# A change to a kernel

A Trainium2 kernel in Tile. Each change is traced through the code before it is run; then its result is given, and at the end why.

## The inputs

From the reference program:

~~~python
D_MODEL = 1024
BATCH = 1
SEQ = 4096
DEPTH = 1
D_MIX = D_MODEL
SWA_WIDTH = D_MIX // 2
SWA_HEAD_DIM = 64
SWA_Q_HEADS = SWA_WIDTH // SWA_HEAD_DIM
SWA_KV_HEADS = 2
SWA_GROUP = SWA_Q_HEADS // SWA_KV_HEADS
WINDOW = 128
BLOCK = 128
ROPE_THETA = 500000.0
ROT_DIM = SWA_HEAD_DIM // 4
GLA_WIDTH = D_MIX - SWA_WIDTH
GLA_HEADS = 4
GLA_DK = GLA_WIDTH // 2 // GLA_HEADS
GLA_DV = GLA_WIDTH // GLA_HEADS
GLA_RANK = 16
GLA_TAU = 16.0
GLA_CHUNK = 64
IN_SPLITS = (
    SWA_Q_HEADS * SWA_HEAD_DIM,
    SWA_KV_HEADS * SWA_HEAD_DIM,
    SWA_KV_HEADS * SWA_HEAD_DIM,
    SWA_WIDTH,
    GLA_HEADS * GLA_DK,
    GLA_HEADS * GLA_DK,
    GLA_HEADS * GLA_DV,
    GLA_WIDTH,
    GLA_RANK,
)
D_IN_PROJ = sum(IN_SPLITS)
EPS = 1e-5
ALPHA = (2 * DEPTH) ** 0.25
BETA = (8 * DEPTH) ** -0.25
kernel_name = 'hymba_swa_sink_gla_deepnorm'
_first_inputs = setup_inputs
_narrow_inputs = setup_inputs
~~~

The reference program's inputs, by name, type and shape:

~~~text
x: float32 [1, 4096, 1024]
positions: int32 [1, 4096]
w_in: float32 [1, 1024, 2832]
gla_w_gate_up: float32 [1, 16, 256]
gla_b_gate: float32 [1, 256]
attn_sinks: float32 [1, 8]
gla_norm_w: float32 [1, 128]
w_out: float32 [1, 1024, 1024]
ln_g: float32 [1, 1024]
ln_b: float32 [1, 1024]
~~~

## The kernel

This version passes the check below.

~~~python
import math
from contextlib import ExitStack
import numpy as np
import concourse.bass as bass
from concourse import mybir
from concourse._compat import with_exitstack
F32 = mybir.dt.float32
F32R = mybir.dt.float32r
I32 = mybir.dt.int32
U32 = mybir.dt.uint32
AF = mybir.ActivationFunctionType
ALU = mybir.AluOpType
AX = mybir.AxisListType
PSUM = bass.MemoryType.PSUM
DRAM = bass.MemoryType.DRAM
P = 128
D = 1024
NK = D // P
HALF = 8
THETA = 500000.0
EPS = 1e-5
ALPHA = 2.0 ** 0.25
NEG = -3.0e38
TWO_PI = 2.0 * math.pi
C1 = 6.28125
C2 = 8.0 * 2.4187564849853515625e-4
C3 = TWO_PI - C1 - C2
MAGIC = 12582912.0
INV_FREQ = [
    float(v)
    for v in (THETA ** (-np.arange(HALF, dtype=np.float64) / HALF)).astype(np.float32)
]
WA = 512 + 256 + 512
WB = 272 + 256 + 512 + 512
K_ID = 0
K_CUM = 128
K_IND = 256
K_CAUS = 258
K_END = 386
@with_exitstack
def layer_kernel(
    ctx: ExitStack,
    tc,
    xt: bass.AP,
    xn: bass.AP,
    pos: bass.AP,
    w_a: bass.AP,
    w_b: bass.AP,
    w_o: bass.AP,
    w_up: bass.AP,
    b_up: bass.AP,
    sinks: bass.AP,
    norm_w: bass.AP,
    ln_g: bass.AP,
    ln_b: bass.AP,
    cst: bass.AP,
    out: bass.AP,
):
    nc = tc.nc
    NB = xt.shape[0]
    act, dve, pool, pe, sp = nc.scalar, nc.vector, nc.gpsimd, nc.tensor, nc.sync
    cp = ctx.enter_context(tc.tile_pool(name="cp", bufs=1))
    wp = ctx.enter_context(tc.tile_pool(name="wp", bufs=1))
    xp = ctx.enter_context(tc.tile_pool(name="xp", bufs=1))
    xw = ctx.enter_context(tc.tile_pool(name="xw", bufs=2))
    ps = ctx.enter_context(tc.tile_pool(name="ps", bufs=2, space=PSUM))
    dr = ctx.enter_context(tc.tile_pool(name="dr", bufs=1, space=DRAM))
    def after(ins, earlier):
        tc.add_manual_dep(
            ins,
            earlier.name,
            mybir.DependencyInfo(mybir.DependencyClass.NoSync, mybir.DependencyReason.DATA),
            reason="table",
        )
    def bank(tag, name):
        return ps.tile([P, 512], F32, tag=tag, name=name)
    mixd = [
        [dr.tile([P, 4, P], F32, tag=f"mx{n}_{h}", name=f"mx{n}_{h}") for h in range(2)]
        for n in range(NB)
    ]
    sumd = [dr.tile([2, 256], F32, tag=f"sm{n}", name=f"sd{n}") for n in range(NB)]
    def split(hdst, ldst, src, heng, leng):
        if heng is act:
            act.copy(hdst, src)
        elif heng is pool:
            pool.tensor_scalar(hdst, src, 1.0, 1.0, ALU.mult, ALU.mult)
        else:
            heng.tensor_copy(hdst, src)
        leng.tensor_tensor(ldst, src, hdst, ALU.subtract)
    def load_chunk(ws, src, k, c0, n, slot, width):
        raw = ws.tile([P, n], F32, tag=f"wraw{n}", name=f"wraw{slot}_{k}")
        sp.dma_start(raw, src[k, :, c0 : c0 + n])
        h = wp.tile([P, width], F32R, tag=f"wh{slot}_{k}", name=f"wh{slot}_{k}")[:, :n]
        l = wp.tile([P, width], F32R, tag=f"wl{slot}_{k}", name=f"wl{slot}_{k}")[:, :n]
        return h, l, raw
    def load_group(wr, src, c0, n, slot, width, early=False):
        hs, ls = [], []
        for k in range(NK):
            raw = wr.tile([P, 512], F32, tag="wraw", name=f"wraw{slot}_{k}")
            sp.dma_start(raw[:, :n], src[k, :, c0 : c0 + n])
            h = wp.tile([P, width], F32R, tag=f"wh{slot}_{k}", name=f"wh{slot}_{k}")
            l = wp.tile([P, width], F32R, tag=f"wl{slot}_{k}", name=f"wl{slot}_{k}")
            split(h[:, :n], l[:, :n], raw[:, :n], act, dve if early or k % 2 == 0 else pool)
            hs.append(h)
            ls.append(l)
        return hs, ls
    def load_halves(wr, src, c0, slot):
        hs, ls = ([wp.tile([P, 512], F32R, tag=f"w{t}{slot}_{k}", name=f"w{t}{slot}_{k}") for k in range(NK)] for t in "hl")
        for i in range(2):
            c = slice(256 * i, 256 * i + 256)
            for k in range(0, NK, 2):
                raw = wr.tile([P, 512], F32, tag="wraw", name=f"wraw{slot}_{k}_{i}")
                for j in range(2):
                    r = raw[:, 256 * j : 256 * j + 256]
                    sp.dma_start(r, src[k + j, :, c0 + 256 * i : c0 + 256 * i + 256])
                    split(hs[k + j][:, c], ls[k + j][:, c], r, act, dve)
        return hs, ls
    xq = xp.tile([P, 4, 2, NK, P], F32R, tag="xq", name="xq")
    def rows_of(n, places=4):
        return xq[:, n % places, 0], xq[:, n % places, 1]
    def fetch_x(n):
        raws = []
        for q in range(2):
            raws.append(xw.tile([P, 4, P], F32, tag="xraw", name=f"xraw{n}_{q}"))
            sp.dma_start(raws[q], xt[n][:, 4 * q : 4 * q + 4])
        return raws
    def split_x(n, raws, heng, leng, places=4):
        h, l = rows_of(n, places)
        for q in range(2):
            s = slice(4 * q, 4 * q + 4)
            split(h[:, s], l[:, s], raws[q], heng, leng)
            yield h, l
    def load_x(n, heng, leng, places):
        for x in split_x(n, fetch_x(n), heng, leng, places):
            pass
        return x
    def project(dst, x, wg, n, k0=0, k1=NK):
        hs, ls = wg
        for k in range(k0, k1):
            a, b = x[0][:, k, :], x[1][:, k, :]
            pe.matmul(dst[:, :n], a, hs[k][:, :n], start=(k == 0), stop=False)
            pe.matmul(dst[:, :n], a, ls[k][:, :n], start=False, stop=False)
            pe.matmul(dst[:, :n], b, hs[k][:, :n], start=False, stop=(k == NK - 1))
    def project_turned(dst, x, wg, cols, k0=0, k1=NK):
        hs, ls = wg
        for k in range(k0, k1):
            a, b = (x[:, :, i, k, :] for i in range(2))
            for i, c in enumerate(cols):
                o = dst[:, 256 * i : 256 * i + 256]
                c = slice(c * P, (c + 1) * P)
                pe.matmul(o, hs[k][:, c], a, start=(k == 0 and i == 0), stop=False)
                pe.matmul(o, hs[k][:, c], b, start=False, stop=False)
                pe.matmul(o, ls[k][:, c], a, start=False, stop=(k == NK - 1 and i == 1))
    with ExitStack() as pa:
        e1 = pa.enter_context(tc.tile_pool(name="e1", bufs=1))
        wr = pa.enter_context(tc.tile_pool(name="wra", bufs=3))
        with ExitStack() as pstart:
            ws = pstart.enter_context(tc.tile_pool(name="wrs", bufs=8))
            wz = pstart.enter_context(tc.tile_pool(name="wz", bufs=1))
            zero = wz.tile([P, 512], F32, tag="zero", name="zero")
            warm = wz.tile([P, 512], F32R, tag="warm", name="warm")
            dve.memset(zero, 0.0)
            dve.tensor_copy(warm, zero)
            pw = bank("c", "warm")
            for i in range(11):
                pe.matmul(pw, warm[:, :P], warm, start=(i == 0), stop=(i == 10))
            raws, xs = [], []
            for m in range(2):
                xs.append(rows_of(m))
            w = []
            for c in range(4):
                s = slice(2 * c, 2 * c + 2)
                for m in range(2):
                    raws.append(ws.tile([P, 2, P], F32, tag="xr2", name=f"xraw{m}_{c}"))
                    sp.dma_start(raws[-1], xt[m][:, s])
                    w.append(load_chunk(ws, w_a, 2 * c + m, 0, 512, 0, 512))
            w += [load_chunk(ws, w_a, k, 512, 256, 1, 272) for k in range(NK)]
            posi = wz.tile([P, NB], I32, tag="posi", name="posi")
            sp.dma_start(posi, pos)
            for c in range(4):
                s = slice(2 * c, 2 * c + 2)
                for m in range(2):
                    split(xs[m][0][:, s], xs[m][1][:, s], raws[2 * c + m], act, dve)
                    split(*w[2 * c + m], act, dve)
            for h, l, raw in w[8:16]:
                split(h, l, raw, act, dve)
            posf = wz.tile([P, NB], F32, tag="posf", name="posf")
            dve.tensor_copy(posf, posi)
            freq = wz.tile([P, HALF], F32, tag="freq", name="freq")
            for i, f in enumerate(INV_FREQ):
                pool.memset(freq[:, i : i + 1], f)
            cosT = e1.tile([P, NB, 2, HALF], F32, tag="cosT", name="cosT")
            sinT = e1.tile([P, NB, 2, HALF], F32, tag="sinT", name="sinT")
            ang = wz.tile([P, NB, HALF], F32, tag="ang", name="ang")
            t1 = wz.tile([P, NB, HALF], F32, tag="t1", name="t1")
            dve.tensor_tensor(
                ang,
                posf.unsqueeze(2).to_broadcast([P, NB, HALF]),
                freq.unsqueeze(1).to_broadcast([P, NB, HALF]),
                ALU.mult,
            )
            dve.tensor_scalar(t1, ang, 1.0 / TWO_PI, MAGIC, ALU.mult, ALU.add)
            dve.tensor_scalar(t1, t1, MAGIC, None, ALU.subtract)
            for c in (C1, C2, C3):
                dve.scalar_tensor_tensor(ang, t1, -c, ang, ALU.mult, ALU.add)
            dve.tensor_scalar(ang, ang, math.pi, -math.pi, ALU.min, ALU.max)
            dve.scalar_tensor_tensor(t1, ang, -1.0, ang, ALU.mult, ALU.max)
            dve.tensor_scalar(t1, t1, -1.0, math.pi / 2, ALU.mult, ALU.add)
            for r in range(2):
                act.activation(sinT[:, :, r, :], ang, AF.Sin)
                act.activation(cosT[:, :, r, :], t1, AF.Sin)
            wq, wkv = (([h for h, _, _ in w[i : i + 8]], [l for _, l, _ in w[i : i + 8]]) for i in (0, 8))
        e2 = pa.enter_context(tc.tile_pool(name="e2", bufs=2))
        a1 = pa.enter_context(tc.tile_pool(name="a1", bufs=1))
        a2 = pa.enter_context(tc.tile_pool(name="a2", bufs=2))
        a4 = pa.enter_context(tc.tile_pool(name="a4", bufs=4))
        cs = cp.tile([P, K_END], F32, tag="cs", name="cs")
        sp.dma_start(cs, cst[:, :K_END])
        ident = cs[:, K_ID : K_ID + P]
        cum = cp.tile([P, P], F32R, tag="cum", name="cum")
        act.copy(cum, cs[:, K_CUM : K_CUM + P])
        caus = cs[:, K_CAUS : K_CAUS + P].bitcast(U32)
        snk = a1.tile([P, 8], F32, tag="snk", name="snk")
        nsnk = a1.tile([P, 8], F32, tag="nsnk", name="nsnk")
        sp.dma_start(snk, sinks.partition_broadcast(P))
        dve.tensor_scalar(nsnk, snk, -1.0, None, ALU.mult)
        upt = e1.tile([P, P], F32, tag="upt", name="upt")
        dve.tensor_tensor(upt, cs[:, K_CAUS : K_CAUS + P], ident, ALU.subtract)
        upper = upt.bitcast(U32)
        neg = e1.tile([P, 1], F32, tag="neg", name="neg")
        pool.memset(neg, NEG)
        wur = cp.tile([P, 256], F32, tag="wur", name="wur")
        pool.memset(wur, 0.0)
        for i in range(4):
            sp.dma_start(wur[32 * i : 32 * i + 16, :], w_up)
            if i % 2 == 0:
                sp.dma_start(wur[32 * i + 16 : 32 * i + 17, :], b_up)
        wuh = cp.tile([P, 256], F32R, tag="wuh", name="wuh")
        act.copy(wuh, wur)
        dve.tensor_tensor(wuh[64:, :], wur[64:, :], wuh[64:, :], ALU.subtract)
        nrm = cp.tile([P, P], F32, tag="nrm", name="nrm")
        sp.dma_start(nrm, norm_w.partition_broadcast(P))
        r4 = [cp.tile([P, 4, 32], F32R, tag=f"r4{i}", name=f"r4{i}") for i in range(2)]
        for i in range(2):
            pool.memset(r4[i].bitcast(F32), 0.0)
            pool.memset(r4[i][:, 0:4:2, 16:17].bitcast(F32), 1.0)
        kd = e1.tile([P, 2, 2, 4, P], F32R, tag="kd", name="kd")
        pool.memset(kd[:, :, :, 3, :].bitcast(F32), 0.0)
        v0 = a4.tile([P, 2, P], F32R, tag="vv", name="vz")
        pool.memset(v0.bitcast(F32), 0.0)
        vvs = {-1: v0}
        tanh = [None]
        def swapped(n):
            return n % 4 < (n - 1) % 4
        def a_q(n, pq):
            qk = e2.tile([P, 10, 64], F32, tag="qk", name=f"qk{n}")
            act.copy(qk[:, :8, :].rearrange("p h d -> p (h d)"), pq)
            return qk
        def a_kv(n, pkv, qk):
            act.copy(qk[:, 8:, :].rearrange("p h d -> p (h d)"), pkv[:, :P])
            cosb = cosT[:, n].rearrange("p a b -> p (a b)").unsqueeze(1).to_broadcast([P, 10, 16])
            sinb = sinT[:, n].rearrange("p a b -> p (a b)").unsqueeze(1).to_broadcast([P, 10, 16])
            ra = e1.tile([P, 10, 16], F32, tag="ra", name=f"ra{n}")
            rb = e1.tile([P, 10, 16], F32, tag="rb", name=f"rb{n}")
            dve.tensor_tensor(ra, qk[:, :, 0:16], cosb, ALU.mult)
            dve.tensor_tensor(rb, qk[:, :, 0:16], sinb, ALU.mult)
            dve.tensor_tensor(qk[:, :, 0:8], ra[:, :, 0:8], rb[:, :, 8:16], ALU.subtract)
            dve.tensor_tensor(qk[:, :, 8:16], ra[:, :, 8:16], rb[:, :, 0:8], ALU.add)
            kk = e2.tile([P, 2, 2, 64], F32, tag="kk", name=f"kk{n}")
            dve.tensor_copy(kk, qk[:, 8:, :].unsqueeze(2).to_broadcast([P, 2, 2, 64]))
            vv = a4.tile([P, 2, P], F32R, tag="vv", name=f"vv{n}")
            vs = vv.rearrange("p a (b d) -> p (a b) d", b=2)
            vin = pkv[:, P : 2 * P].rearrange("p (a d) -> p a d", a=2)
            act.copy(vs[:, 0:4:3, :], vin)
            dve.tensor_tensor(vs[:, 1:3, :], vin, vs[:, 0:4:3, :], ALU.subtract)
            vvs[n] = vv
            return kk
        def a_turn_k(n, kk):
            cur = n % 4
            tk = bank("tp", f"tk{n}")
            for kv in range(2):
                pe.transpose(tk[:, kv * P : (kv + 1) * P], kk[:, kv].rearrange("p a d -> p (a d)"), ident)
            tkv = tk[:, : 2 * P].rearrange("p (a s) -> p a s", a=2)
            act.copy(kd[:, :, 0, cur, :], tkv)
            dve.tensor_tensor(kd[:, :, 1, cur, :], tkv, kd[:, :, 0, cur, :], ALU.subtract)
        def a_turn_q(n, qk):
            tq = bank("tp", f"tq{n}")
            for j in range(4):
                pe.transpose(
                    tq[:, j * P : (j + 1) * P],
                    qk[:, 2 * j : 2 * j + 2, :].rearrange("p h d -> p (h d)"),
                    ident,
                )
            qs = e1.tile([P, 8, P], F32R, tag="qs", name=f"qs{n}")
            tqv = tq.rearrange("p (j s) -> p j s", j=4)
            act.copy(qs[:64, :4, :], tqv[:64])
            dve.tensor_tensor(qs[64:, :4, :], tqv[:64], qs[:64, :4, :], ALU.subtract)
            act.copy(qs[:64, 4:, :], tqv[64:])
            dve.tensor_tensor(qs[64:, 4:, :], tqv[64:], qs[:64, 4:, :], ALU.subtract)
            return qs
        sgs = {}
        def a_gate(n, pg):
            if n % 2 == 0:
                sgs[n] = sgs[n + 1] = a2.tile([P, 4, 2, P], F32, tag="sg", name=f"sg{n}")
            sg = sgs[n][:, 2 * (n % 2) : 2 * (n % 2) + 2].rearrange("p j m s -> p (j m s)")
            tanh[0] = act.activation(sg, pg, AF.Tanh, scale=0.5)
            dve.scalar_tensor_tensor(sg, sg, 1.0, pg, ALU.add, ALU.mult)
        def a_scores(n, qs):
            cur, prv = n % 4, (n - 1) % 4
            lo, hi = min(cur, prv), max(cur, prv)
            ci = 0 if swapped(n) else 1
            mx = a2.tile([P, 8], F32, tag="mx", name=f"mx{n}")
            ngm = a2.tile([P, 8], F32, tag="ngm", name=f"ngm{n}")
            den = a2.tile([P, 8], F32, tag="den", name=f"den{n}")
            es = a2.tile([P, 8], F32, tag="es", name=f"es{n}")
            rec = a2.tile([P, 8], F32, tag="rec", name=f"rec{n}")
            upb = upper.unsqueeze(1).to_broadcast([P, 2, P])
            pn = []
            for g in range(2):
                gs = slice(4 * g, 4 * g + 4)
                sc = []
                for h2 in range(2):
                    psc = bank("cd"[g], f"psc{n}_{g}_{h2}")
                    for e in range(2):
                        h = 4 * g + 2 * h2 + e
                        o = psc[:, e * 256 : (e + 1) * 256]
                        for hl in range(2):
                            pe.matmul(
                                o,
                                qs[:, h, :],
                                kd[:, g, hl, lo : hi + 1 : hi - lo, :],
                                start=(hl == 0),
                                stop=(hl == 1),
                            )
                    v = psc.rearrange("p (e b s) -> p e b s", e=2, b=2)
                    dve.copy_predicated(v[:, :, ci, :], upb, neg.unsqueeze(2).to_broadcast([P, 2, P]) if n == 0 else v[:, :, 1 - ci, :])
                    h = 4 * g + 2 * h2
                    dve.tensor_reduce(mx[:, h : h + 2], v[:, :, ci, :], axis=AX.X, op=ALU.max)
                    sc += [v[:, e, ci, :] for e in range(2)]
                    if h2 == 0:
                        yield
                dve.scalar_tensor_tensor(ngm[:, gs], mx[:, gs], -0.125, nsnk[:, gs], ALU.mult, ALU.min)
                dve.tensor_tensor(es[:, gs], ngm[:, gs], snk[:, gs], ALU.add)
                pr = a2.tile([P, 4, P], F32, tag="pr", name=f"pr{n}_{g}")
                for i in range(4):
                    h = 4 * g + i
                    act.activation(
                        pr[:, i], sc[i], AF.Exp, bias=ngm[:, h : h + 1], scale=0.125, accum_out=den[:, h : h + 1]
                    )
                act.activation(es[:, gs], es[:, gs], AF.Exp)
                dve.tensor_tensor(den[:, gs], den[:, gs], es[:, gs], ALU.add)
                dve.reciprocal(rec[:, gs], den[:, gs])
                dve.tensor_tensor(pr, pr, rec[:, gs].unsqueeze(2).to_broadcast([P, 4, P]), ALU.mult)
                pn.append(pr)
                yield pn
        def a_out(n, pn):
            att = a1.tile([P, 512], F32, tag="att", name=f"att{n}")
            tmp = a1.tile([P, 512], F32, tag="tmp", name=f"tmp{n}")
            pos_ = [bank("d", f"po{n}_{g}") for g in range(2)]
            parts = {}
            def turn(g):
                pt = bank("tp", f"pt{n}_{g}")
                for i in range(4):
                    pe.transpose(pt[:, i * P : (i + 1) * P], pn[g][:, i], ident)
                hl = a2.tile([P, 2, 4, P], F32, tag="hl", name=f"hl{n}_{g}")
                ptv = pt.rearrange("p (h s) -> p h s", h=4)
                hr = hl[:, 0].bitcast(F32R)
                act.copy(hr, ptv)
                dve.tensor_tensor(hl[:, 1].bitcast(F32R), ptv, hr, ALU.subtract)
                for i in range(2):
                    for b in range(2):
                        sg_ = 1 - 2 * b
                        o = a1.tile([P, 4, P], F32R, tag=f"p{b}{i}", name=f"p{b}{i}_{n}_{g}")
                        pool.affine_select(
                            o,
                            hl[:, i],
                            [[0, 4], [sg_, P]],
                            ALU.is_gt if b else ALU.is_ge,
                            0.0,
                            base=0,
                            channel_multiplier=-sg_,
                        )
                        parts[g, b, i] = o
            def mul(g):
                po = pos_[g]
                for i in range(2):
                    for b in range(2):
                        pe.matmul(
                            po,
                            vvs[n - b][:, g, :],
                            parts.pop((g, b, i)).rearrange("p h s -> p (h s)"),
                            start=(b == 0 and i == 0),
                            stop=(b == 1 and i == 1),
                        )
                m, c = (slice(0, 64), slice(64, 128)) if g == 0 else (slice(64, 128), slice(0, 64))
                act.copy(tmp[m], po[c])
                dve.tensor_tensor(att[m], po[m], tmp[m], ALU.add)
            turn(0)
            yield
            turn(1)
            yield
            mul(0)
            yield
            mul(1)
            yield
            dve.scalar_tensor_tensor(
                att.rearrange("p (j s) -> p j s", j=4),
                att.rearrange("p (j s) -> p j s", j=4),
                0.5,
                sgs[n][:, :, n % 2, :],
                ALU.mult,
                ALU.mult,
            )
            sp.dma_start(mixd[n][0].rearrange("p a s -> p (a s)"), att)
            yield
        scores, wb, qks, kks = None, {}, {}, {}
        for n in range(NB):
            last = n == NB - 1
            raws = fetch_x(n + 2) if 0 < n < NB - 2 else None
            both = n in (0, NB - 2)
            group = [n, n + 1] if both else [] if n in (1, NB - 1) else [n]
            pqs = [bank("pj", f"pq{m}") for m in group]
            for i in range(4):
                for m, pq in zip(group, pqs):
                    project(pq, xs[m], wq, 512, 2 * i, 2 * i + 2)
                if scores:
                    pn = next(scores)
            for m, pq in zip(group, pqs):
                qks[m] = a_q(m, pq)
            if n == NB - 2:
                wb["v"] = load_group(wr, w_b, 528, 512, 0, 512)
            for m in group:
                pkv = bank("tp" if n == 0 else "pj", f"pkv{m}")
                project(pkv, xs[m], wkv, 256)
                kks[m] = a_kv(m, pkv, qks[m])
            if n == 0:
                wg = load_halves(wr, w_a, 768, 2)
                raws = fetch_x(2)
            if n == NB - 2:
                wb["q"] = load_group(wr, w_b, 0, 272, 1, 272)
            if n == 2:
                wb["k"] = load_group(wr, w_b, 272, 256, 3, 256)
            po = a_out(n - 1, pn) if n > 0 else iter(())
            pg = bank("pj", f"pg{n}")
            next(po, None)
            parts = split_x(n + 2, raws, pool, dve) if raws else iter(())
            cols = (0, 1) if n % 2 == 0 else (2, 3)
            xpair = xq[:, n // 2 % 2 * 2 : n // 2 % 2 * 2 + 2]
            project_turned(pg, xpair, wg, cols, 0, 3)
            next(po, None)
            project_turned(pg, xpair, wg, cols, 3, 6)
            next(po, None)
            next(parts, None)
            a_turn_k(n, kks[n])
            project_turned(pg, xpair, wg, cols, 6, 7)
            qs = a_turn_q(n, qks[n])
            xs.extend(parts)
            project_turned(pg, xpair, wg, cols, 7, 8)
            next(po, None)
            if last:
                bx_next = load_x(0, pool, dve, 2)
                wb["g"] = load_group(wr, w_b, 1040, 512, 2, 512)
            a_gate(n, pg)
            next(po, None)
            scores = a_scores(n, qs)
        for pn in scores:
            pass
        for _ in a_out(NB - 1, pn):
            pass
    table = act.preload_act_table_set("natural_log_exp_and_others")
    after(table.ins, tanh[0].ins)
    def log_(dst, src, **kw):
        after(act.activation(dst, src, AF.Ln, **kw).ins, table.ins)
    with ExitStack() as pb:
        wr = pb.enter_context(tc.tile_pool(name="wrb", bufs=3))
        f1 = pb.enter_context(tc.tile_pool(name="f1", bufs=1))
        f2 = pb.enter_context(tc.tile_pool(name="f2", bufs=2))
        b1 = pb.enter_context(tc.tile_pool(name="b1", bufs=1))
        b2 = pb.enter_context(tc.tile_pool(name="b2", bufs=2))
        am = [b1.tile([P, 4, P], F32, tag=f"am{i}", name=f"am{i}") for i in range(2)]
        diag = [
            [xq[:, 2 + i, t // 2, 4 * (t % 2) : 4 * (t % 2) + 4].rearrange("p (j a) s -> p j a s", j=2) for i in range(2)]
            for t in range(4)
        ]
        qbh, qbl, sbh, sbl = diag
        for i in range(2):
            for t in (qbh, qbl, sbh, sbl):
                pool.memset(t[i].bitcast(F32), 0.0)
            pool.memset(am[i], 0.0)
        causb = caus.unsqueeze(1).to_broadcast([P, 4, P])
        B = [dict() for _ in range(NB)]
        def b_qr(n, pq):
            rin = pq[:, 256:272].unsqueeze(1).to_broadcast([P, 2, 16])
            act.copy(r4[n % 2][:, 0:4:2, :16], rin)
            dve.tensor_tensor(r4[n % 2][:, 1:4:2, :16], rin, r4[n % 2][:, 0:4:2, :16], ALU.subtract)
            q = f1.tile([P, 256], F32, tag="q", name=f"bqs{n}")
            act.mul(q, pq[:, :256], 0.125)
            B[n]["q"] = q
        def b_turn_r(n):
            tr = bank("tp", f"tr{n}")
            pe.transpose(tr[:, :P], r4[n % 2].rearrange("p a b -> p (a b)").bitcast(F32), ident)
            rT = f2.tile([P, P], F32R, tag="rT", name=f"rT{n}")
            act.copy(rT, tr[:, :P])
            B[n]["rT"] = rT
        def b_decay(n):
            pz = bank("d", f"pz{n}")
            pe.matmul(pz[:, :256], B[n]["rT"], wuh, start=True, stop=True)
            la = f1.tile([P, 256], F32, tag="la", name=f"la{n}")
            lt = f1.tile([P, 256], F32, tag="lt", name=f"lt{n}")
            act.activation(lt, pz[:, :256], AF.Abs)
            act.activation(lt, lt, AF.Exp, scale=-1.0)
            log_(lt, lt, bias=1.0)
            dve.scalar_tensor_tensor(la, pz[:, :256], 0.0, lt, ALU.min, ALU.subtract)
            B[n]["raw"] = la
            lah = f2.tile([P, 256], F32R, tag="lah", name=f"lah{n}")
            lal = f2.tile([P, 256], F32R, tag="lal", name=f"lal{n}")
            split(lah, lal, la, act, dve)
            B[n]["la"] = lah, lal
        def b_sums(n):
            lah, lal = B[n]["la"]
            pc = bank("d", f"pc{n}")
            pe.matmul(pc[:, :256], cum[:, :P], lah, start=True, stop=False)
            pe.matmul(pc[:, :256], cum[:, :P], lal, start=False, stop=True)
            r0 = f1.tile([P, 256], F32, tag="r0", name=f"r0{n}")
            r1 = f1.tile([P, 256], F32, tag="r1", name=f"r1{n}")
            dve.tensor_tensor(r0[0:32], B[n]["raw"][0:32], pc[0:32, :256], ALU.subtract)
            act.copy(r1[96:], pc[96:, :256])
            sp.dma_start(sumd[n][0:1, :], r0[0:1, :])
            sp.dma_start(sumd[n][1:2, :], r1[127:128, :])
            sm = b2.tile([P, 2, 2], F32, tag="sm", name=f"sm{n}")
            with nc.allow_non_contiguous_dma(reason="one row to one column"):
                sp.dma_start(sm, sumd[n].rearrange("r (j p) -> p r j", p=P))
            B[n]["sm"] = sm
            ee = f1.tile([P, 256], F32, tag="ee", name=f"ee{n}")
            ff = f1.tile([P, 256], F32, tag="ff", name=f"ff{n}")
            act.activation(ff, pc[:, :256], AF.Exp, scale=-1.0 / 16.0)
            act.activation(ee, pc[:, :256], AF.Exp, scale=1.0 / 16.0)
            B[n]["ff"] = ff
            qp = f1.tile([P, 256], F32, tag="qp", name=f"qp{n}")
            pool.tensor_tensor(qp, B[n]["q"], ee, ALU.mult)
            B[n]["qp"] = qp
        def b_state(n):
            if n == 0:
                return
            st, e = B[n - 1]["tot"], n % 2
            dd = b2.tile([P, 2], F32, tag="dd", name=f"dd{n}")
            dve.tensor_tensor(dd, B[n]["sm"][:, 0, :], B[n - 1]["sm"][:, 1, :], ALU.add)
            act.activation(dd, dd, AF.Exp, scale=1.0 / 16.0)
            B[n]["dd"] = dd
            s_new = b2.tile([P, 2, P], F32, tag="st", name=f"st{n}")
            for j in range(2):
                dve.tensor_scalar(s_new[:, j, :], st[:, j, :], B[n]["dd"][:, j : j + 1], None, ALU.mult)
            B[n]["st"] = s_new
            for a in range(2):
                rows = slice(64 * a, 64 * a + 64)
                act.copy(sbh[e][rows, :, a, :], s_new[rows])
                pool.tensor_tensor(
                    sbl[e][rows, :, a, :], s_new[rows], sbh[e][rows, :, a, :], ALU.subtract
                )
        def b_k(n, pk):
            kp = f1.tile([P, 256], F32, tag="kp", name=f"kp{n}")
            dve.tensor_tensor(kp, pk[:, :256], B[n]["ff"], ALU.mult)
            B[n]["kp"] = kp
        def b_turn(n):
            kp, qp, e = B[n]["kp"], B[n]["qp"], n % 2
            tp = bank("tp", f"tb{n}")
            for j in range(2):
                pe.transpose(tp[:, j * P : (j + 1) * P], qp[:, j * P : (j + 1) * P], ident)
            for j in range(2):
                pe.transpose(tp[:, (2 + j) * P : (3 + j) * P], kp[:, j * P : (j + 1) * P], ident)
            th = b2.tile([P, 4, P], F32R, tag="th", name=f"bth{n}")
            tl = b2.tile([P, 4, P], F32R, tag="tl", name=f"btl{n}")
            split(th, tl, tp.rearrange("p (a s) -> p a s", a=4), act, dve)
            for a in range(2):
                rows = slice(64 * a, 64 * a + 64)
                act.copy(qbh[e][rows, :, a, :], th[rows, :2, :])
                dve.tensor_copy(qbl[e][rows, :, a, :], tl[rows, :2, :])
            kph = b2.tile([P, 256], F32R, tag="kph", name=f"kph{n}")
            kpl = b2.tile([P, 256], F32R, tag="kpl", name=f"kpl{n}")
            split(kph, kpl, kp, act, pool)
            B[n]["t"], B[n]["kh"] = (th, tl), (kph, kpl)
        def b_attn(n):
            e = n % 2
            th, tl = B[n]["t"]
            pat = bank("c", f"pat{n}")
            for j in range(2):
                o = pat[:, j * 256 : (j + 1) * 256]
                qh_ = qbh[e][:, j].rearrange("p a s -> p (a s)")
                ql_ = qbl[e][:, j].rearrange("p a s -> p (a s)")
                pe.matmul(o, th[:, 2 + j, :], qh_, start=True, stop=False)
                pe.matmul(o, th[:, 2 + j, :], ql_, start=False, stop=False)
                pe.matmul(o, tl[:, 2 + j, :], qh_, start=False, stop=True)
            dve.copy_predicated(am[e], causb, pat.rearrange("p (h s) -> p h s", h=4))
            ah = b1.tile([P, 4, P], F32R, tag="ah", name=f"ah{n}")
            al = b1.tile([P, 4, P], F32R, tag="al", name=f"al{n}")
            split(ah, al, am[e], act, dve)
            B[n]["a"] = ah, al
        def b_update(n):
            kph, kpl = B[n]["kh"]
            vv = B[n]["v"]
            pu = bank("d", f"pu{n}")
            for j in range(2):
                o = pu[:, j * 256 : (j + 1) * 256]
                js = slice(j * P, (j + 1) * P)
                vh, vl = (vv[:, 2 * j : 2 * j + 2, i, :] for i in range(2))
                pe.matmul(o, kph[:, js], vh, start=True, stop=False)
                pe.matmul(o, kph[:, js], vl, start=False, stop=False)
                pe.matmul(o, kpl[:, js], vh, start=False, stop=True)
            tot = b2.tile([P, 2, P], F32, tag="tot", name=f"tot{n}")
            puv = pu.rearrange("p (j a v) -> p j a v", j=2, a=2)
            for a in range(2):
                rows = slice(64 * a, 64 * a + 64)
                if n > 0:
                    dve.tensor_tensor(tot[rows], puv[rows, :, a, :], B[n]["st"][rows], ALU.add)
                else:
                    dve.tensor_copy(tot[rows], puv[rows, :, a, :])
            B[n]["tot"] = tot
        def b_split_v(n, pv):
            vv = f2.tile([P, 4, 2, P], F32R, tag="vv", name=f"bvv{n}")
            split(vv[:, :, 0, :], vv[:, :, 1, :], pv.rearrange("p (h v) -> p h v", h=4), act, dve)
            B[n]["v"] = vv
        def b_gate(n, pg):
            gs = b1.tile([P, 512], F32, tag="gs", name=f"gs{n}")
            gw = b2.tile([P, 4, P], F32, tag="gw", name=f"gw{n}")
            act.activation(gs, pg, AF.Abs)
            act.activation(gs, gs, AF.Exp, scale=-1.0)
            log_(gs, gs, bias=1.0)
            dve.scalar_tensor_tensor(gs, pg, 0.0, gs, ALU.min, ALU.subtract)
            act.activation(gs, gs, AF.Exp)
            dve.tensor_tensor(
                gw,
                pg.rearrange("p (h v) -> p h v", h=4),
                nrm.unsqueeze(1).to_broadcast([P, 4, P]),
                ALU.mult,
            )
            pool.tensor_tensor(gw, gw, gs.rearrange("p (h v) -> p h v", h=4), ALU.mult)
            B[n]["gw"] = gw
        def b_out(n):
            e = n % 2
            (th, tl), (ah, al), vv = B[n]["t"], B[n]["a"], B[n]["v"]
            om = b1.tile([P, 4, P], F32, tag="om", name=f"om{n}")
            for j in range(2):
                po = bank("c", f"bo{n}_{j}").rearrange("p (a i v) -> p a i v", a=2, i=2)
                for a in range(2):
                    h = 2 * j + a
                    pe.matmul(po[:, a], ah[:, h, :], vv[:, h], start=(a == 0), stop=False)
                for a in range(2):
                    h = 2 * j + a
                    pe.matmul(
                        po[:, a, 0], al[:, h, :], vv[:, h, 0], start=False, stop=(n == 0 and a == 1)
                    )
                if n > 0:
                    o = po[:, :, 0, :]
                    sh_ = sbh[e][:, j].rearrange("p a v -> p (a v)")
                    sl_ = sbl[e][:, j].rearrange("p a v -> p (a v)")
                    pe.matmul(o, th[:, j, :], sh_, start=False, stop=False)
                    pe.matmul(o, th[:, j, :], sl_, start=False, stop=False)
                    pe.matmul(o, tl[:, j, :], sh_, start=False, stop=True)
                oj = om[:, 2 * j : 2 * j + 2, :]
                act.copy(oj, po[:, :, 1, :])
                dve.tensor_tensor(oj, po[:, :, 0, :], oj, ALU.add)
            sq = b1.tile([P, 4, P], F32, tag="gs", name=f"sq{n}")
            ms = b2.tile([P, 4], F32, tag="ms", name=f"ms{n}")
            rs = b2.tile([P, 4], F32, tag="rs", name=f"rs{n}")
            nt = b2.tile([P, 4], F32, tag="nt", name=f"nt{n}")
            act.activation(sq, om, AF.Square)
            dve.tensor_reduce(ms, sq, axis=AX.X, op=ALU.add)
            rsqrt_eps(act, dve, log_, ms, rs, nt, 1.0 / P)
            og = b1.tile([P, 512], F32, tag="og", name=f"og{n}")
            for h in range(4):
                hs = slice(h * P, (h + 1) * P)
                dve.scalar_tensor_tensor(
                    og[:, hs], om[:, h, :], rs[:, h : h + 1], B[n]["gw"][:, h, :], ALU.mult, ALU.mult
                )
            B[n]["og"] = og
        def b_store(n):
            og = B[n]["og"]
            to = bank("tp", f"to{n}")
            for h in range(4):
                hs = slice(h * P, (h + 1) * P)
                pe.transpose(to[:, hs], og[:, hs], ident)
            mb = b1.tile([P, 512], F32, tag="mb", name=f"mb{n}")
            act.copy(mb, to)
            sp.dma_start(mixd[n][1].rearrange("p a s -> p (a s)"), mb)
            B[n].clear() if n + 1 >= NB else None
        wo = [None, None]
        for n in range(NB):
            x, last = bx_next, n == NB - 1
            if not last:
                bx_next = load_x(n + 1, pool, dve, 2)
            pq = bank("pj", f"bq{n}")
            project(pq, x, wb["q"], 272, 0, 4)
            if n > 0:
                b_attn(n - 1)
                b_state(n - 1)
            project(pq, x, wb["q"], 272, 4, NK)
            b_qr(n, pq)
            pv = bank("pj", f"bv{n}")
            project(pv, x, wb["v"], 512, 0, 1)
            if n > 0:
                b_update(n - 1)
            project(pv, x, wb["v"], 512, 1, 2)
            b_turn_r(n)
            project(pv, x, wb["v"], 512, 2, 4)
            if n > 0:
                b_out(n - 1)
            project(pv, x, wb["v"], 512, 4, 5)
            b_decay(n)
            project(pv, x, wb["v"], 512, 5, NK)
            b_split_v(n, pv)
            if last:
                wo[0] = load_group(wr, w_o, 0, 512, 0, 512)
            pk = bank("pj", f"bk{n}")
            project(pk, x, wb["k"], 256)
            pg = bank("c", f"bg{n}")
            project(pg, x, wb["g"], 512, 0, 2)
            b_sums(n)
            b_k(n, pk)
            if n > 0:
                b_store(n - 1)
            project(pg, x, wb["g"], 512, 2, 6)
            b_turn(n)
            project(pg, x, wb["g"], 512, 6, NK)
            b_gate(n, pg)
            if last:
                wo[1] = load_group(wr, w_o, 512, 512, 2, 512)
        b_attn(NB - 1)
        b_state(NB - 1)
        b_update(NB - 1)
        b_out(NB - 1)
        b_store(NB - 1)
    with ExitStack() as pcx:
        c1 = pcx.enter_context(tc.tile_pool(name="c1", bufs=1))
        c2 = pcx.enter_context(tc.tile_pool(name="c2", bufs=2))
        lg = c1.tile([P, D], F32, tag="lg", name="lg")
        lb = c1.tile([P, D], F32, tag="lb", name="lb")
        sp.dma_start(lg, ln_g.partition_broadcast(P))
        sp.dma_start(lb, ln_b.partition_broadcast(P))
        for n in range(NB):
            raws = []
            for q in range(2):
                raws.append(xw.tile([P, 4, P], F32, tag="xraw", name=f"mr{n}_{q}"))
                sp.dma_start(raws[q], mixd[n][q])
            xr = c2.tile([P, D], F32, tag="xr", name=f"xr{n}")
            sp.dma_start(xr, xn[n * P : (n + 1) * P, :])
            mh, ml = rows_of(n)
            for q in range(2):
                s = slice(4 * q, 4 * q + 4)
                split(mh[:, s], ml[:, s], raws[q], act, dve)
            y = c2.tile([P, D], F32, tag="y", name=f"y{n}")
            st = c2.tile([P, 2, 6], F32, tag="st", name=f"cst{n}")
            mv = c2.tile([P, 2], F32, tag="mv", name=f"mv{n}")
            for i in range(2):
                s = slice(512 * i, 512 * i + 512)
                py = bank(("pj", "tp")[n % 2], f"py{n}_{i}")
                project(py, (mh, ml), wo[i], 512)
                dve.scalar_tensor_tensor(y[:, s], xr[:, s], ALPHA, py, ALU.mult, ALU.add)
                dve.bn_stats(st[:, i, :], y[:, s])
            dve.bn_aggr(mv, st.rearrange("p a b -> p (a b)"))
            rs = c2.tile([P, 1], F32, tag="rs", name=f"crs{n}")
            nt = c2.tile([P, 1], F32, tag="nt", name=f"cnt{n}")
            rsqrt_eps(act, dve, log_, mv[:, 1:2], rs, nt, 1.0)
            rows = slice(n * P, (n + 1) * P)
            if n == NB - 1:
                for i in range(2):
                    s = slice(512 * i, 512 * i + 512)
                    dve.scalar_tensor_tensor(y[:, s], y[:, s], mv[:, 0:1], lg[:, s], ALU.subtract, ALU.mult)
                    dve.scalar_tensor_tensor(y[:, s], y[:, s], rs, lb[:, s], ALU.mult, ALU.add)
                    sp.dma_start(out[rows, s], y[:, s])
                break
            nb_ = c2.tile([P, 1], F32, tag="nb", name=f"nb{n}")
            dve.scalar_tensor_tensor(nb_, mv[:, 0:1], -1.0, rs, ALU.mult, ALU.mult)
            act.activation(y, y, AF.Identity, bias=nb_, scale=rs)
            pool.tensor_tensor(y, y, lg, ALU.mult)
            dve.tensor_tensor(y, y, lb, ALU.add)
            sp.dma_start(out[rows, :], y)
def rsqrt_eps(act, dve, log_, ms, rs, nt, scale):
    dve.tensor_scalar(ms, ms, scale, EPS, ALU.mult, ALU.add)
    log_(rs, ms)
    act.activation(rs, rs, AF.Exp, scale=-0.5)
    dve.tensor_tensor(nt, rs, rs, ALU.mult)
    dve.scalar_tensor_tensor(nt, nt, -0.5, ms, ALU.mult, ALU.mult)
    dve.scalar_tensor_tensor(rs, nt, 1.5, rs, ALU.add, ALU.mult)
def constants():
    q = np.arange(P)[:, None]
    k = np.arange(P)[None, :]
    neg = np.float32(NEG)
    prev = np.where(k > q, np.float32(0), neg).astype(np.float32)
    cur = np.where(k <= q, np.float32(0), neg).astype(np.float32)
    none = np.full((P, P), neg, np.float32)
    ident = np.eye(P, dtype=np.float32)
    j, i = q, k
    cum = np.where((i >= 64) & (j >= 64) & (j <= i), 1.0, 0.0) - np.where(
        (i < 64) & (j > i) & (j < 64), 1.0, 0.0
    )
    ind = np.stack([np.arange(P) < 64, np.arange(P) >= 64], 1)
    caus = j <= i
    return np.concatenate(
        [ident, cum, ind, caus, prev, cur, cur, prev, cur, none], axis=1
    ).astype(np.float32)
def layout(x, positions, w_in, gla_w_gate_up, gla_b_gate, attn_sinks, gla_norm_w, w_out, ln_g, ln_b):
    f = lambda a: np.asarray(a)
    x = f(x)[0]
    nb = x.shape[0] // P
    xt = np.ascontiguousarray(x.reshape(nb, P, NK, P).transpose(0, 3, 2, 1))
    w = f(w_in)[0]
    o = np.cumsum([0, 512, 128, 128, 512, 256, 256, 512, 512, 16])
    part = [w[:, o[i] : o[i + 1]] for i in range(9)]
    pair = lambda t: t.reshape(t.shape[0], 2, 4, 64).transpose(0, 2, 1, 3).reshape(t.shape[0], 512)
    rows = lambda t: np.ascontiguousarray(t.reshape(NK, P, t.shape[1]))
    w_a = rows(np.concatenate([pair(part[0]), part[1], part[2], pair(part[3])], axis=1))
    w_b = rows(np.concatenate([part[4], part[8], part[5], part[6], part[7]], axis=1))
    wo = f(w_out)[0]
    wo = np.concatenate([pair(wo[:512].T).T, wo[512:]], axis=0)
    return {
        "xt": xt,
        "xn": np.ascontiguousarray(x),
        "pos": np.ascontiguousarray(f(positions)[0].reshape(nb, P).T),
        "w_a": w_a,
        "w_b": w_b,
        "w_o": rows(np.ascontiguousarray(wo)),
        "w_up": f(gla_w_gate_up)[0],
        "b_up": f(gla_b_gate),
        "sinks": f(attn_sinks)[0],
        "norm_w": f(gla_norm_w)[0],
        "ln_g": f(ln_g)[0],
        "ln_b": f(ln_b)[0],
        "cst": constants(),
    }
def kernel(**inputs):
    import concourse.bacc as _bacc
    import concourse.tile as _tile
    from concourse.bass_utils import run_bass_kernel_spmd as _run
    nc = _bacc.Bacc("TRN2", target_bir_lowering=False, num_devices=1)
    arrays, args = {}, []
    for name, a in layout(**inputs).items():
        a = np.ascontiguousarray(a)
        arrays[f"in_{name}_dram"] = a
        args.append(
            nc.dram_tensor(f"in_{name}_dram", a.shape, mybir.dt.from_np(a.dtype), kind="ExternalInput").ap()
        )
    seq = arrays["in_xn_dram"].shape[0]
    args.append(nc.dram_tensor("out_0_dram", (seq, D), F32, kind="ExternalOutput").ap())
    with _tile.TileContext(nc) as tc:
        layer_kernel(tc, *args)
    r = _run(nc, [arrays], core_ids=[0])
    return r.results[0]["out_0_dram"].reshape(1, seq, D)
~~~

## The check

Each version is built for the chip and then run in the instruction-level simulator with its race detector on. The run must end, and the outputs must be finite and agree with the reference within bounds. A version can fail by a data race, a semaphore race, a deadlock, NaN or inf, wrong values, a read of memory that it has not written, or a refusal by the build. The simulator fills memory that was never written with NaN and refuses most reads of bytes that still belong to an earlier tile. Tile gives a tile its slot at its first write; tiles of one tag take their slots in the order in which the code first writes them, while other ready work may be reordered; a deadlock over slots is found when the kernel is built. The race detector takes semaphore waits and drains, with what follows from them, as order. Queue order serves between TensorE's matmuls and transposes, except in the row-tile case below; on another engine it does not order a compute instruction's write after an earlier compute instruction's read, whatever the distance. It also counts as data races, when nothing orders them, two engines on one PSUM bank and 32-partition quadrant, reads included; two matmuls from different row tiles of one tiling mode into one bank and quadrant; and two Pool instructions in which different Q7 cores both read or both write the same 16 partitions, the cores being counted from each operand's start partition. A wait on an engine's compute instruction covers its earlier compute instructions. Most reads of SBUF or PSUM bytes last written under another tensor's name are refused, padding included.

## Change 1, to the kernel above

~~~diff
--- before.py
+++ after.py
@@ -62,7 +62,7 @@
     cp = ctx.enter_context(tc.tile_pool(name="cp", bufs=1))
     wp = ctx.enter_context(tc.tile_pool(name="wp", bufs=1))
     xp = ctx.enter_context(tc.tile_pool(name="xp", bufs=1))
-    xw = ctx.enter_context(tc.tile_pool(name="xw", bufs=2))
+    xw = ctx.enter_context(tc.tile_pool(name="xw", bufs=6))
     ps = ctx.enter_context(tc.tile_pool(name="ps", bufs=2, space=PSUM))
     dr = ctx.enter_context(tc.tile_pool(name="dr", bufs=1, space=DRAM))
     def after(ins, earlier):
@@ -93,10 +93,10 @@
         h = wp.tile([P, width], F32R, tag=f"wh{slot}_{k}", name=f"wh{slot}_{k}")[:, :n]
         l = wp.tile([P, width], F32R, tag=f"wl{slot}_{k}", name=f"wl{slot}_{k}")[:, :n]
         return h, l, raw
-    def load_group(wr, src, c0, n, slot, width, early=False):
+    def load_group(src, c0, n, slot, width, early=False):
         hs, ls = [], []
         for k in range(NK):
-            raw = wr.tile([P, 512], F32, tag="wraw", name=f"wraw{slot}_{k}")
+            raw = xw.tile([P, 512], F32, tag="raw", name=f"wraw{slot}_{k}")
             sp.dma_start(raw[:, :n], src[k, :, c0 : c0 + n])
             h = wp.tile([P, width], F32R, tag=f"wh{slot}_{k}", name=f"wh{slot}_{k}")
             l = wp.tile([P, width], F32R, tag=f"wl{slot}_{k}", name=f"wl{slot}_{k}")
@@ -104,12 +104,12 @@
             hs.append(h)
             ls.append(l)
         return hs, ls
-    def load_halves(wr, src, c0, slot):
+    def load_halves(src, c0, slot):
         hs, ls = ([wp.tile([P, 512], F32R, tag=f"w{t}{slot}_{k}", name=f"w{t}{slot}_{k}") for k in range(NK)] for t in "hl")
         for i in range(2):
             c = slice(256 * i, 256 * i + 256)
             for k in range(0, NK, 2):
-                raw = wr.tile([P, 512], F32, tag="wraw", name=f"wraw{slot}_{k}_{i}")
+                raw = xw.tile([P, 512], F32, tag="raw", name=f"wraw{slot}_{k}_{i}")
                 for j in range(2):
                     r = raw[:, 256 * j : 256 * j + 256]
                     sp.dma_start(r, src[k + j, :, c0 + 256 * i : c0 + 256 * i + 256])
@@ -118,22 +118,24 @@
     xq = xp.tile([P, 4, 2, NK, P], F32R, tag="xq", name="xq")
     def rows_of(n, places=4):
         return xq[:, n % places, 0], xq[:, n % places, 1]
-    def fetch_x(n):
+    def fetch_x(n, heng, places=4):
         raws = []
         for q in range(2):
-            raws.append(xw.tile([P, 4, P], F32, tag="xraw", name=f"xraw{n}_{q}"))
-            sp.dma_start(raws[q], xt[n][:, 4 * q : 4 * q + 4])
+            s = slice(4 * q, 4 * q + 4)
+            raws.append(xw.tile([P, 512], F32, tag="raw", name=f"xraw{n}_{q}").rearrange("p (k s) -> p k s", k=4))
+            sp.dma_start(raws[q], xt[n][:, s])
+            if heng is pool:
+                pool.tensor_scalar(rows_of(n, places)[0][:, s], raws[q], 1.0, 1.0, ALU.mult, ALU.mult)
         return raws
-    def split_x(n, raws, heng, leng, places=4):
+    def rest_x(n, raws, q, places=4):
         h, l = rows_of(n, places)
+        s = slice(4 * q, 4 * q + 4)
+        return dve.tensor_tensor(l[:, s], raws[q], h[:, s], ALU.subtract)
+    def load_x(n, places):
+        raws = fetch_x(n, pool, places)
         for q in range(2):
-            s = slice(4 * q, 4 * q + 4)
-            split(h[:, s], l[:, s], raws[q], heng, leng)
-            yield h, l
-    def load_x(n, heng, leng, places):
-        for x in split_x(n, fetch_x(n), heng, leng, places):
-            pass
-        return x
+            rest_x(n, raws, q, places)
+        return rows_of(n, places)
     def project(dst, x, wg, n, k0=0, k1=NK):
         hs, ls = wg
         for k in range(k0, k1):
@@ -153,7 +155,6 @@
                 pe.matmul(o, ls[k][:, c], a, start=False, stop=(k == NK - 1 and i == 1))
     with ExitStack() as pa:
         e1 = pa.enter_context(tc.tile_pool(name="e1", bufs=1))
-        wr = pa.enter_context(tc.tile_pool(name="wra", bufs=3))
         with ExitStack() as pstart:
             ws = pstart.enter_context(tc.tile_pool(name="wrs", bufs=8))
             wz = pstart.enter_context(tc.tile_pool(name="wz", bufs=1))
@@ -249,7 +250,7 @@
         v0 = a4.tile([P, 2, P], F32R, tag="vv", name="vz")
         pool.memset(v0.bitcast(F32), 0.0)
         vvs = {-1: v0}
-        tanh = [None]
+        tanh, hl_last, qs_last = [None], [None], [None]
         def swapped(n):
             return n % 4 < (n - 1) % 4
         def a_q(n, pq):
@@ -296,7 +297,7 @@
             act.copy(qs[:64, :4, :], tqv[:64])
             dve.tensor_tensor(qs[64:, :4, :], tqv[:64], qs[:64, :4, :], ALU.subtract)
             act.copy(qs[:64, 4:, :], tqv[64:])
-            dve.tensor_tensor(qs[64:, 4:, :], tqv[64:], qs[:64, 4:, :], ALU.subtract)
+            qs_last[0] = dve.tensor_tensor(qs[64:, 4:, :], tqv[64:], qs[:64, 4:, :], ALU.subtract)
             return qs
         sgs = {}
         def a_gate(n, pg):
@@ -366,7 +367,7 @@
                 ptv = pt.rearrange("p (h s) -> p h s", h=4)
                 hr = hl[:, 0].bitcast(F32R)
                 act.copy(hr, ptv)
-                dve.tensor_tensor(hl[:, 1].bitcast(F32R), ptv, hr, ALU.subtract)
+                hl_last[0] = dve.tensor_tensor(hl[:, 1].bitcast(F32R), ptv, hr, ALU.subtract)
                 for i in range(2):
                     for b in range(2):
                         sg_ = 1 - 2 * b
@@ -416,50 +417,55 @@
         scores, wb, qks, kks = None, {}, {}, {}
         for n in range(NB):
             last = n == NB - 1
-            raws = fetch_x(n + 2) if 0 < n < NB - 2 else None
+            raws = fetch_x(n + 2, pool) if 0 < n < NB - 2 else None
             both = n in (0, NB - 2)
             group = [n, n + 1] if both else [] if n in (1, NB - 1) else [n]
             pqs = [bank("pj", f"pq{m}") for m in group]
             for i in range(4):
                 for m, pq in zip(group, pqs):
-                    project(pq, xs[m], wq, 512, 2 * i, 2 * i + 2)
+                    project(pq, xs[m], wq, 512, (0, 3, 5, 7)[i], (3, 5, 7, 8)[i])
                 if scores:
                     pn = next(scores)
             for m, pq in zip(group, pqs):
                 qks[m] = a_q(m, pq)
             if n == NB - 2:
-                wb["v"] = load_group(wr, w_b, 528, 512, 0, 512)
+                wb["v"] = load_group(w_b, 528, 512, 0, 512)
             for m in group:
                 pkv = bank("tp" if n == 0 else "pj", f"pkv{m}")
                 project(pkv, xs[m], wkv, 256)
                 kks[m] = a_kv(m, pkv, qks[m])
             if n == 0:
-                wg = load_halves(wr, w_a, 768, 2)
-                raws = fetch_x(2)
+                wg = load_halves(w_a, 768, 2)
+                raws = fetch_x(2, pool)
             if n == NB - 2:
-                wb["q"] = load_group(wr, w_b, 0, 272, 1, 272)
+                wb["q"] = load_group(w_b, 0, 272, 1, 272)
             if n == 2:
-                wb["k"] = load_group(wr, w_b, 272, 256, 3, 256)
+                wb["k"] = load_group(w_b, 272, 256, 3, 256)
             po = a_out(n - 1, pn) if n > 0 else iter(())
             pg = bank("pj", f"pg{n}")
             next(po, None)
-            parts = split_x(n + 2, raws, pool, dve) if raws else iter(())
             cols = (0, 1) if n % 2 == 0 else (2, 3)
             xpair = xq[:, n // 2 % 2 * 2 : n // 2 % 2 * 2 + 2]
-            project_turned(pg, xpair, wg, cols, 0, 3)
+            next(po, None)
+            project_turned(pg, xpair, wg, cols, 1, 3)
             next(po, None)
             project_turned(pg, xpair, wg, cols, 3, 6)
             next(po, None)
-            next(parts, None)
+            if raws:
+                ins = rest_x(n + 2, raws, 0)
+                if n > 0:
+                    after(ins.ins, hl_last[0].ins)
             a_turn_k(n, kks[n])
             project_turned(pg, xpair, wg, cols, 6, 7)
             qs = a_turn_q(n, qks[n])
-            xs.extend(parts)
+            if raws:
+                after(rest_x(n + 2, raws, 1).ins, qs_last[0].ins)
+                xs.append(rows_of(n + 2))
             project_turned(pg, xpair, wg, cols, 7, 8)
             next(po, None)
             if last:
-                bx_next = load_x(0, pool, dve, 2)
-                wb["g"] = load_group(wr, w_b, 1040, 512, 2, 512)
+                bx_next = load_x(0, 2)
+                wb["g"] = load_group(w_b, 1040, 512, 2, 512)
             a_gate(n, pg)
             next(po, None)
             scores = a_scores(n, qs)
@@ -472,7 +478,6 @@
     def log_(dst, src, **kw):
         after(act.activation(dst, src, AF.Ln, **kw).ins, table.ins)
     with ExitStack() as pb:
-        wr = pb.enter_context(tc.tile_pool(name="wrb", bufs=3))
         f1 = pb.enter_context(tc.tile_pool(name="f1", bufs=1))
         f2 = pb.enter_context(tc.tile_pool(name="f2", bufs=2))
         b1 = pb.enter_context(tc.tile_pool(name="b1", bufs=1))
@@ -687,7 +692,7 @@
         for n in range(NB):
             x, last = bx_next, n == NB - 1
             if not last:
-                bx_next = load_x(n + 1, pool, dve, 2)
+                bx_next = load_x(n + 1, 2)
             pq = bank("pj", f"bq{n}")
             project(pq, x, wb["q"], 272, 0, 4)
             if n > 0:
@@ -709,7 +714,7 @@
             project(pv, x, wb["v"], 512, 5, NK)
             b_split_v(n, pv)
             if last:
-                wo[0] = load_group(wr, w_o, 0, 512, 0, 512)
+                wo[0] = load_group(w_o, 0, 512, 0, 512)
             pk = bank("pj", f"bk{n}")
             project(pk, x, wb["k"], 256)
             pg = bank("c", f"bg{n}")
@@ -723,7 +728,7 @@
             project(pg, x, wb["g"], 512, 6, NK)
             b_gate(n, pg)
             if last:
-                wo[1] = load_group(wr, w_o, 512, 512, 2, 512)
+                wo[1] = load_group(w_o, 512, 512, 2, 512)
         b_attn(NB - 1)
         b_state(NB - 1)
         b_update(NB - 1)
@@ -739,7 +744,7 @@
         for n in range(NB):
             raws = []
             for q in range(2):
-                raws.append(xw.tile([P, 4, P], F32, tag="xraw", name=f"mr{n}_{q}"))
+                raws.append(xw.tile([P, 512], F32, tag="raw", name=f"mr{n}_{q}").rearrange("p (k s) -> p k s", k=4))
                 sp.dma_start(raws[q], mixd[n][q])
             xr = c2.tile([P, D], F32, tag="xr", name=f"xr{n}")
             sp.dma_start(xr, xn[n * P : (n + 1) * P, :])
~~~

### Trace

1. Hunks in order.
- `xw` goes from `bufs=2` to `bufs=6`.
- `load_group` and `load_halves` lose `wr` and draw `xw` tag "raw".
- `fetch_x` draws tag "raw" and issues the pool high copy at once. `rest_x` does the DVE low part. `split_x` is gone and `load_x` is rebuilt.
- Pools "wra" and "wrb" go.
- `hl_last` and `qs_last` record DVE instructions.
- In the phase A loop: `project` k ranges are (0,3),(3,5),(5,7),(7,8). There is a second `next(po, None)` before the gate projection. `project_turned(pg, xpair, wg, cols, 0, 3)` becomes `1, 3`. `rest_x` is called with `after`, and `xs.append(rows_of(n + 2))` replaces the extend.
- Callers in phase B and the loads of `mixd` in the last phase move to the new signatures and the tag "raw".

2. Space, phase A, bytes per partition, with each tile padded to 32 bytes.
- cp: 1568+512+1024+1024+512+1024 = 5664.
- wp: 32768+17408+32768+16384 = 99328.
- xp 32768; xw 6×2048 = 12288.
- e1: 2048+2048+512+32+8192+640+640+4096 = 18208.
- e2: 5120+2048 = 7168.
- a1: 64+4096+8192 = 12352.
- a2: 8192+320+4096+8192 = 20800.
- a4: 4096.

The sum is 212672. The SBUF page of the Trainium skill puts about 208 KiB as usable on trn2, so only a small margin remains. The start phase replaces e2, a1, a2 and a4 (44416) by ws 32768 and wz 6432, so it is smaller. Phase B holds 150048 for cp, wp, xp and xw, plus f1 9216, f2 13312, b1 16384 and b2 about 20800, near 209800. It fits.

3. Can the shared tag "raw" deadlock? At n=0, `load_halves` takes eight tiles, then `fetch_x(2)` takes two. Each half tile is freed by its act and DVE split, which needs only its own DMA. At n=2, `fetch_x(4)` takes two, then `load_group` for "k" takes eight. If those come round to the x slots, their DMAs await `rest_x(4, raws, 0)` and `rest_x(4, raws, 1)`. Those need `hl_last[0]` from `turn` of `a_out(1)` and `qs_last[0]` from `a_turn_q(2)`. Neither chain reads `wb["k"]` or any later "raw" tile, so there is no cycle. At n=30 `0 < n < NB - 2` is false, so no x raw is held during the loads of "v" and "q".

4. Is `hl_last[0]` set when used? At n=0 `if n > 0` skips it. At n=1 two `next(po, None)` calls run `turn(0)` and `turn(1)` first, and each sets it. `qs_last[0]` is set by `a_turn_q(n)` just above its use. Both targets and both sources are DVE instructions, the earlier one earlier in code, so the edges run forward.

5. Does the early pool copy overwrite live rows of `xq`? n=2 writes place 0 (block 4). Place 0 was last read by the gate projections of n=0 and n=1, which use `xpair` 0:2, and by q/kv of block 0. All are earlier in code, so Tile makes the write wait. n=3 writes place 1 while `xpair` is 2:4. n=29 writes place 3 (block 31), with `xpair` 0:2. `load_x(0, 2)` at n=31 writes place 0 while `xpair` is 2:4. These close on the access history of `xq`.

6. `a_out` yields five times: turn, turn, mul, mul, store. The loop calls `next(po, None)` six times, and the sixth returns the default. The final multiply reads `sgs[n - 1]`, written by the previous trip's `a_gate`, so moving it before this trip's `a_gate` loses nothing. The scores generator still gets four calls per trip. `xs` gets block 2 at n=0, block 3 at n=1, and so on to block 31 at n=29, in time for `both` at n=30.

7. The q projection: the ranges (0,3),(3,5),(5,7),(7,8) cover k=0 to 7 once each, so `start=(k == 0)` and `stop=(k == NK - 1)` both fire. That one is sound.

8. The gate projection: does it also cover every k? The calls in a trip are `project_turned(pg, xpair, wg, cols, 1, 3)`, then `3, 6`, `6, 7` and `7, 8`. Covered k: 1, 2, 3, 4, 5, 6, 7. No call passes k=0; the added line in front of it is only `next(po, None)`. The products of `hs[0]`, `ls[0]` with x chunk 0, which is 128 of the 1024 contraction rows, are missing from every gate.

9. The start flag goes with it. `pe.matmul(o, hs[k][:, c], a, start=(k == 0 and i == 0), stop=False)` is the only start in the function, so no matmul into `pg` ever starts a group. The PSUM page of the Trainium skill says that a matmul without `first_mm` adds where the written bit is set and overwrites where it is clear, and that the bits belong to the bank, not the tile.

10. What is in the bank? Trip n=0: `pq0` and `pq1` take both "pj" slots, and `pkv` uses "tp". `pg0` then takes a slot one of them has released. `project(pq, ..., 512)` started on k=0 and wrote 512 columns on 128 partitions, so all bits are set and the bank holds q values. `pg0` becomes q plus seven eighths of the gate product. Trip n=1: `group` is empty, so `pg1` also follows an earlier full bank. In a middle trip, a slot last used by a 256-column `pkv` has bits set in the first 256 columns and clear above. There the lower half adds to k/v and the upper half overwrites. At n=31 the group is empty again, and the bank again holds an earlier tile.

11. Is any of that NaN? Everything left in those banks was written by matmuls from finite inputs, and the clear columns are overwritten. So the gate is finite and wrong. `a_gate` turns it into `sg`, `a_out` multiplies the attention by it, and it goes to `mixd[n][0]`, the output projection and the final norm. Half of the mix is wrong in all 32 blocks, far beyond rounding.

12. Could the simulator refuse instead? Adding to bytes last written under `pq0` uses another tile's data. The later reads by `act.activation(sg, pg, AF.Tanh, scale=0.5)` see bytes that `pg` wrote. Whether the accumulate itself counts as a refused read is not shown. The passing code already writes columns 256 to 511 with start=False first, after the start has cleared their bits, so a refusal would have to depend on the bits. The written-bit model by itself gives wrong sums.

13. Weighing: space, slots, manual edges and `xq` reuse hold. The lost k=0 step is certain on every schedule, from the first trip. The forecast is finite wrong values, with a refusal of the stale accumulate as the lesser possibility.

Verdict before the run: it gives wrong values (chance of passing: 2 in 100).

### Result

The version read memory that it had not written, or went out of bounds.

~~~text
RuntimeError: Attempt to read data for psum tensor pg0_607 (id: 6) accessed memory that's potentially conflicting with
  - pq0_401 (line 76, id: 2)
~~~

## Trying a fix

Steps 8 to 10 found this fault. The message's `pg0_607` (id 6) is the first gate bank, and `pq0_401` (id 2, line 76) is the q projection's tile that held it. Without k=0, the first gate matmul accumulates onto that tile's bytes. A repair must supply k=0 with its start, once per trip.

~~~diff
--- before.py
+++ after.py
@@ -447,4 +447,5 @@
             cols = (0, 1) if n % 2 == 0 else (2, 3)
             xpair = xq[:, n // 2 % 2 * 2 : n // 2 % 2 * 2 + 2]
+            project_turned(pg, xpair, wg, cols, 0, 1)
             next(po, None)
             project_turned(pg, xpair, wg, cols, 1, 3)
~~~

The gate calls now cover k=0 to 7 once each, and the first matmul into `pg` clears the whole bank's bits, so no stale accumulate remains. No tile, slot or byte of space is added, and the failing version already got past the build. The remaining risk is a later fault that the early stop hid, such as in the pool copies into `xq` or the shared "raw" tiles; steps 3 to 6 hold for these, so a pass is likely. Chance of passing: 92 in 100.

The patched version read memory that it had not written, or went out of bounds.

~~~text
RuntimeError: Attempt to read data for sbuf tensor sg0_673 (id: 122) accessed memory that's potentially conflicting with
  - wraw0_1_202 (line 91, id: 14)
  - wraw0_2_208 (line 91, id: 18)
~~~

### A second try, on top of the first

The first fault is gone: `pg0` is no longer refused, and a second fault that it hid now shows. Id 122, `sg0_673`, is the gate tile shared by blocks 0 and 1. `a_gate(0)` fills its j=0 and 1; `a_gate(1)` fills j=2 and 3. `a_out(0)` multiplies by `sgs[n][:, :, n % 2, :]`, all four. The added `next(po, None)` makes five calls before `a_gate` in trip 1, and the fifth runs that multiply, so it reads an unwritten half. Its bytes last belonged to the start phase's raw chunks `wraw0_1_202` (id 14) and `wraw0_2_208` (id 18), both from line 91. Step 6 missed this. A repair can leave four calls before `a_gate` and the fifth after it. Dropping the call behind `1, 3` does so and keeps the change's earlier `turn(1)`.

~~~diff
--- before.py
+++ after.py
@@ -450,5 +450,4 @@
             next(po, None)
             project_turned(pg, xpair, wg, cols, 1, 3)
-            next(po, None)
             project_turned(pg, xpair, wg, cols, 3, 6)
             next(po, None)
~~~

In each trip the calls now run turn, turn, mul, mul, and after `a_gate` the multiply and store, so all four parts of `sg` are written when they are read. Both turns still precede `rest_x`, so `hl_last[0]` is set. The "tp" and "d" banks keep their order of first writes, and space is unchanged. What remains is a fault later in the run, in the `xq` copies or the phase B loads, which seems unlikely. Chance of passing: 92 in 100.

The patched version passed the check.

The run of the first try shows that `0, 1` alone ends the bank refusal; the last run shows that both edits pass. The patch cures both faults (the patched version was not run on a chip) and gives up the earlier `mul` calls. Dropping `next(po, None)` behind `3, 6` would also leave four calls before `a_gate`, untried. Two slips: "steps 3 to 6 hold", but step 6 is false; "In each trip" excludes n=0, where `po` is empty.

## Why change 1 failed

Two rules decide the case. By the PSUM page of the Trainium skill, a matmul without `first_mm` adds where the bit is set. The check refuses most reads of bytes that belong to an earlier tile, and an add onto such bytes is among the reads it refuses. Before the change, `project_turned(pg, xpair, wg, cols, 0, 3)` brought the start, and the fifth `next(po, None)` stood behind `a_gate(n, pg)`.

A chip would be harmed: by the same rule it would silently add the first gate to q values (not run).

The trace in hindsight. Steps 8 to 10 found the first fault; step 12 misjudged how it shows. It says "Whether the accumulate itself counts as a refused read is not shown" and leaves the outcome at wrong sums. It also notes that a refusal would have to depend on the bits, and the check's simulator does follow them. The refusal comes at the first gate matmul, before any output can be compared.

Step 10 also errs on the middle trip. With the two "pj" slots in turn, trip 2 takes `pq2`, `pkv2`, `pg2`, so `pg2` likely follows the full bank of `pq2`. A bank last used by a 256-column `pkv` would likely come only at n=30 and n=31.

Step 6 is false where it says that `sgs[n - 1]` was written by the previous trip's `a_gate` and that moving the multiply "loses nothing". That holds only when block n - 1 is odd; the run of the first try refused the multiply for block 0. So step 13's forecast of finite wrong values is false on both counts: with k=0 restored, the check still refused a read. The space total of 212672 holds, and the patched version changes neither tiles nor slots.

To carry over. When a change re-cuts the k ranges of an accumulation, check that they still cover every k once and that k=0, where the start flag sits, comes first. If no start remains, expect the check to refuse the first add onto a bank whose bits an earlier tile set, before any value is compared. When a call of a generator is added, recount which of its steps now runs before the writes that it reads.
